# A change to a kernel

A Trainium2 kernel in Tile. Each change is traced through the code before it is run; then its result is given, and at the end why.

## The inputs

From the reference program:

~~~python
D_MODEL = 2048
BATCH = 1
SEQ = 512
DEPTH = 1
SGU_WIDTH = D_MODEL // 2
SGU_CHUNK = 128
SGU_GROUPS = 8
SGU_GROUP_DIM = SGU_WIDTH // SGU_GROUPS
HY_WIDTH = D_MODEL // 2
HY_ORDER = 2
HY_SHORT = 3
HY_EMB = 33
HY_BANDS = (HY_EMB - 1) // 2
HY_FILTER_HIDDEN = 64
HY_DIRS = 2
HY_DECAY_TARGET = 1e-2
HY_FAST_DECAY = 0.3
HY_SLOW_DECAY = 1.5
HY_FILTER_INIT_SCALE = 0.05
N_BRANCHES = 2
D_FF = 4 * D_MODEL
IN_WIDTH = 2 * SGU_WIDTH + (HY_ORDER + 1) * HY_WIDTH + N_BRANCHES * D_MODEL
N_MOD = 6
DEEPNORM_ALPHA = (2.0 * DEPTH) ** 0.25
DEEPNORM_BETA = (8.0 * DEPTH) ** -0.25
LN_EPS = 1e-5
kernel_name = "hybrid_gmlp_hyena_deepnorm_adaln_block"
~~~

The reference program's inputs, by name, type and shape:

~~~text
x: float32 [1, 512, 2048]
c: float32 [1, 2048]
w_ada: float32 [1, 2048, 12288]
b_ada: float32 [1, 12288]
w_in: float32 [1, 2048, 9216]
b_in: float32 [1, 9216]
sgu_ln_g: float32 [1, 1024]
sgu_ln_b: float32 [1, 1024]
sgu_w: float32 [1, 8, 128, 128]
sgu_b: float32 [1, 8, 128]
hy_conv_w: float32 [1, 3, 3072]
hy_conv_b: float32 [1, 3072]
hy_w1: float32 [1, 33, 64]
hy_b1: float32 [1, 64]
hy_w2: float32 [1, 64, 64]
hy_b2: float32 [1, 64]
hy_freq: float32 [1, 64]
hy_w3: float32 [1, 64, 4096]
hy_skip: float32 [1, 2, 1024]
w_branch_a: float32 [1, 1024, 2048]
w_branch_b: float32 [1, 1024, 2048]
w_o: float32 [1, 2048, 2048]
b_o: float32 [1, 2048]
ln1_g: float32 [1, 2048]
ln1_b: float32 [1, 2048]
w_m1: float32 [1, 2048, 8192]
b_m1: float32 [1, 8192]
w_m2: float32 [1, 8192, 2048]
b_m2: float32 [1, 2048]
ln2_g: float32 [1, 2048]
ln2_b: float32 [1, 2048]
~~~

## The kernel

This version passes the check below.

~~~python
import math
from contextlib import ExitStack
import numpy as np
import concourse.bass as bass
import concourse.tile as tile
from concourse import mybir
from concourse._compat import with_exitstack
from concourse.masks import make_identity
F32 = mybir.dt.float32
F32R = mybir.dt.float32r
AF = mybir.ActivationFunctionType
OP = mybir.AluOpType
PSUM = bass.MemoryType.PSUM
DRAM = bass.MemoryType.DRAM
P = 128
D = 2048
L = 512
KC = D // P
W = 1024
FF = 8192
SLAB = 8
NSLAB = FF // (SLAB * P)
HID = 64
EMB = 33
LN_EPS = 1e-5
ALPHA = 2.0 ** 0.25
N2 = 2 * L
TWO_PI = 2.0 * math.pi
C1 = 6.28125
C2 = float(np.float32(np.round((TWO_PI - C1) * 2.0 ** 21) / 2.0 ** 21))
C3 = float(np.float32(TWO_PI - C1 - C2))
MAGIC = 1.5 * 2.0 ** 23
@with_exitstack
def block_kernel(ctx: ExitStack, tc: tile.TileContext, t):
    nc = tc.nc
    const = ctx.enter_context(tc.tile_pool(name="const", bufs=1))
    heap = ctx.enter_context(tc.tile_pool(name="heap", bufs=39))
    actp = ctx.enter_context(tc.tile_pool(name="actp", bufs=KC))
    wts = ctx.enter_context(tc.tile_pool(name="wts", bufs=3))
    small = ctx.enter_context(tc.tile_pool(name="small", bufs=2))
    dram = ctx.enter_context(tc.tile_pool(name="dram", bufs=1, space=DRAM))
    psum = ctx.enter_context(tc.tile_pool(name="psum", bufs=8, space=PSUM))
    ALL = slice(0, L)
    HALVES = slice(0, L // 2), slice(L // 2, L)
    def slot(name, dt=F32):
        return heap.tile([P, 512], dt, name=name, tag="slot")
    def slot_pair(name):
        return slot(name + "h", F32R), slot(name + "l", F32R)
    def act_pair(kc):
        both = actp.tile([P, 1024], F32R, name=f"act{kc}", tag="act")
        return both[:, 0:512], both[:, 512:1024]
    def bank(name):
        return psum.tile([P, 512], F32, name=name, tag="bank")
    def f32(ap):
        return ap.bitcast(F32)
    def load(dst, src):
        nc.sync.dma_start(dst, src)
        return dst
    def split(src, hi, lo):
        nc.scalar.copy(hi, src)
        nc.vector.tensor_tensor(lo, src, f32(hi), op=OP.subtract)
    def blocks():
        w_in, w_o, w1, w2 = t["w_in"], t["w_o"], t["w_m1"], t["w_m2"]
        for kp in range(8):
            for cg in (4, 5):
                yield w_in, cg, kp
        def groups():
            for cg in (6, 7, 8, 9, 14):
                yield w_in, cg
            for cg in range(4):
                if cg < 3:
                    yield w_in, 15 + cg
                yield t["w_b"], cg
            for cg in (2, 3, 10, 0, 1):
                yield w_in, cg
            for cg in range(4):
                yield t["w_a"], cg
                if cg < 3:
                    yield w_in, 11 + cg
            for cg in (0, 1, 2, 3, 2, 3):
                yield w_o, cg
            for s in range(NSLAB):
                n = SLAB // 4
                for cg in range(n) if s else (0, 1, 0, 1):
                    yield w1, s * n + cg
                for cg in (0, 1, 2, 3) if s < NSLAB - 1 else (0, 1, 2, 3, 2, 3):
                    yield w2, s * 4 + cg
        for w, cg in groups():
            for kp in range(w.shape[1]):
                yield w, cg, kp
    class Weights:
        def __init__(self):
            self.blocks = blocks()
            self.raw, self.ready, self.ahead, self.done = [], [], 1, False
        def load(self):
            w, cg, kp = next(self.blocks, (None, 0, 0))
            if w is None:
                self.done = True
                return
            raw = wts.tile([P, 1024], F32, name="wraw", tag="wraw")
            load(raw, w[cg, kp])
            self.raw.append((raw, (w.name, cg, kp)))
        def prepare(self):
            while self.raw and len(self.ready) <= self.ahead:
                raw, what = self.raw.pop(0)
                hi = wts.tile([P, 1024], F32R, name="whi", tag="whi")
                lo = wts.tile([P, 1024], F32R, name="wlo", tag="wlo")
                split(raw, hi, lo)
                self.ready.append((hi, lo, what))
                self.load()
        def take(self, w, cg, kp):
            self.prepare()
            hi, lo, what = self.ready.pop(0)
            assert what == (w.name, cg, kp), (what, w.name, cg, kp)
            return hi, lo
    weights = Weights()
    background = []
    def dense_steps(out, w, cg, pairs, act, tok=ALL, by_token=False, stages=None, tail=False):
        n = tok.stop - tok.start
        full = [bank(f"d{i}") for i in range(4)]
        out.extend(b[:, :n] for b in full)
        def products(i, kp, hi, lo):
            for j in range(2):
                kc = 2 * kp + j
                ah, al = act[kc]
                first, last = kc == 0, kc == 2 * pairs - 1
                if by_token:
                    s = slice(i * P, (i + 1) * P)
                    c = slice(512 * j, 512 * (j + 1))
                    terms = (ah[:, s], hi[:, c]), (ah[:, s], lo[:, c]), (al[:, s], hi[:, c])
                else:
                    s = slice(512 * j + i * P, 512 * j + (i + 1) * P)
                    terms = (hi[:, s], ah[:, tok]), (hi[:, s], al[:, tok]), (lo[:, s], ah[:, tok])
                for m, (a, b) in enumerate(terms):
                    nc.tensor.matmul(out[i], a, b, start=first and m == 0, stop=last and m == 2)
                if not tail or kp < pairs - 2:
                    yield
        kept = []
        for kp in range(pairs):
            hi, lo = weights.take(w, cg, kp)
            if tail and kp >= pairs - 2:
                kept.append((kp, hi, lo))
                if len(kept) == 2:
                    for i in range(4):
                        for k_ in kept:
                            for _ in products(i, *k_):
                                pass
                        for f in (stages or {}).get("tail", ()) if i == 1 else ():
                            f()
            else:
                live = [products(i, kp, hi, lo) for i in range(4)]
                for _ in range(2):
                    for g in live:
                        next(g)
            for f in (stages or {}).get(kp, ()):
                f()
            if background:
                background.pop(0)()
            yield
    def dense(*args, **kw):
        out = []
        for _ in dense_steps(out, *args, **kw):
            pass
        return out
    def rstd_of(var):
        ve, sd, y, q, r = (small.tile(list(var.shape), F32, name=f"rs{k}", tag=f"rs{k}") for k in range(5))
        nc.vector.tensor_scalar(ve, var, 0.0, LN_EPS, op0=OP.max, op1=OP.add)
        nc.scalar.activation(sd, ve, AF.Sqrt)
        nc.vector.reciprocal(y, sd)
        nc.vector.tensor_mul(q, y, y)
        nc.vector.tensor_mul(q, q, ve)
        nc.vector.tensor_scalar(q, q, -0.5, 1.5, op0=OP.mult, op1=OP.add)
        nc.vector.tensor_mul(r, y, q)
        return r
    def cload(name, shape):
        return load(const.tile(list(shape), F32, name="c_" + name), t[name])
    hw1 = cload("hw1", (EMB, HID))
    featT = load(slot("featT")[:EMB], t["featT"])
    hcol = cload("hcol", (HID, 3))
    hw2 = cload("hw2", (HID, HID))
    bada = cload("bada", (P, 6, KC))
    cond = const.tile([P, D], F32, name="cond")
    for h in range(4):
        c_ = slice(512 * h, 512 * (h + 1))
        load(cond[:, c_], t["c"][:, c_].broadcast_to([P, 512]))
    ident = const.tile([P, P], F32, name="ident")
    make_identity(nc, ident)
    inv_d = const.tile([P, 1], F32, name="inv_d")
    nc.vector.memset(inv_d, 1.0 / D)
    mean4 = const.tile([P, P], F32, name="mean4")
    nc.vector.memset(mean4, 1.0 / 512.0)
    dots = const.tile([P, 6, KC, 2], F32, name="dots")
    mod = const.tile([P, 6, KC], F32, name="mod")
    class Modulation:
        def __init__(self, order, room=lambda: 0):
            self.order, self.raw, self.room = [(m, kc, h) for m, kc in order for h in range(2)], [], room
        def load(self):
            early = sum(r[0] for r in self.raw)
            more = early < min(self.room(), 8)
            if self.order and (more or len(self.raw) - early < 3):
                m, kc, h = self.order.pop(0)
                if more:
                    raw = actp.tile([P, 1024], F32, name="araw", tag="act")
                else:
                    raw = wts.tile([P, 1024], F32, name="araw", tag="araw")
                load(raw, t["ada"][m, kc, h])
                self.raw.append((more, raw, m, kc, h))
        def step(self):
            _, raw, m, kc, h = self.raw.pop(0)
            nc.vector.scalar_tensor_tensor(raw, raw, 1.0, cond[:, 1024 * h:1024 * (h + 1)], op0=OP.mult,
                                           op1=OP.mult, accum_out=dots[:, m, kc, h:h + 1])
            if len(self.raw) < 8:
                self.load()
    def mod_sum(m, kc):
        nc.vector.tensor_tensor(mod[:, m, kc], dots[:, m, kc, 0], dots[:, m, kc, 1], op=OP.add)
        nc.vector.tensor_tensor(mod[:, m, kc], mod[:, m, kc], bada[:, m, kc], op=OP.add)
    spec = dram.tile([2, 2, 4, 2, P, 512], F32, name="spec")
    hfb = const.tile([HID, 2], F32, name="hfb")
    nc.vector.tensor_scalar(hfb, hcol[:, 0:2], hcol[:, 2:3], None, op0=OP.mult)
    class Sine:
        def __init__(self, w, x, hid, out):
            self.out = out[:HID]
            ps = bank("flt")
            nc.tensor.matmul(ps[:HID], w, x, start=True, stop=True)
            nc.scalar.activation(self.out, ps[:HID], AF.Identity, bias=hfb[:, hid:hid + 1], scale=hcol[:, 2:3])
        def finish(self):
            s, k = self.out, slot("sine_k")[:HID]
            nc.vector.tensor_scalar(k, s, 1.0 / TWO_PI, MAGIC, op0=OP.mult, op1=OP.add)
            nc.vector.tensor_scalar(k, k, -MAGIC, None, op0=OP.add)
            for c in (C1, C2, C3):
                nc.vector.scalar_tensor_tensor(s, k, -c, s, op0=OP.mult, op1=OP.add)
            nc.vector.tensor_scalar(s, s, math.pi, -math.pi, op0=OP.min, op1=OP.max)
            nc.scalar.activation(s, s, AF.Sin)
            return s
    def table(name, tiles):
        out = [load(slot(name), t[name][i]) for i in range(tiles)]
        def columns(k):
            return out[k // 4][:, k % 4 * P:(k % 4 + 1) * P]
        return columns
    class Forward:
        def __init__(self, src, cs):
            self.src, self.cs = src, cs
        def minus(self, out, a, b):
            if self.cs:
                nc.vector.scalar_tensor_tensor(out, a, -1.0, b, op0=OP.mult, op1=OP.add)
            else:
                nc.vector.tensor_tensor(out, a, b, op=OP.subtract)
        def even(self):
            ee = bank("f_ee")
            nc.tensor.matmul(ee, fc(4 * self.cs), self.src[0], start=True, stop=True)
            self.e0, self.ea = slot("bf_e0"), slot("bf_ea")
            nc.scalar.copy(self.e0, ee)
            self.eo = bank("f_eo")
            nc.tensor.matmul(self.eo, fc(4 * self.cs + 1), self.src[2], start=True, stop=True)
        def odd(self):
            self.o = []
            for cols in ((2, 3), (6, 8)) if self.cs == 0 else ((6, 7), (2, 9)):
                o = bank("f_o")
                for i, k in enumerate(cols):
                    nc.tensor.matmul(o, fc(k), self.src[2 * i + 1], start=(i == 0), stop=(i == 1))
                self.o.append(o)
        def sums(self, tiles):
            nc.vector.tensor_tensor(self.ea, self.e0, self.eo, op=OP.add)
            self.minus(self.e0, self.e0, self.eo)
            for half, e in enumerate((self.ea, self.e0)):
                o = self.o[half]
                nc.vector.tensor_tensor(tiles[half], e, o, op=OP.add)
                self.minus(tiles[2 + half], e, o)
    PARTS = [(o, hf, cs) for o, hf in ((1, 1), (1, 0), (0, 0), (0, 1)) for cs in range(2)]
    class Filters:
        def __init__(self):
            self.one = Sine(hw1, featT, 0, slot("sine"))
            self.a2 = slot("sine")
            nc.gpsimd.memset(self.a2[HID:], 0.0)
            nc.gpsimd.memset(self.a2[HID:HID + 1, 0:1], 1.0)
            self.src, self.raw, self.stores, self.kept, self.win = [], [], [], {}, []
        def middle(self):
            self.two = Sine(hw2, self.one.finish(), 1, self.a2)
        def ready(self):
            self.two.finish()
            self.a2 = self.a2.rearrange("h (p k) -> h k p", k=4)
        def fetch(self, n):
            o, hf, cs = PARTS[n]
            if cs == 0:
                w = [slot("w3") for _ in range(2)]
                for d in range(2):
                    load(w[d][:HID], t["w3"][o, hf, d])
                both = slot("w3p")
                load(both[HID:HID + 1], t["skip"][o, hf:hf + 1])
                self.raw.append((w, both))
            if n in (0, 2):
                for i in (2, 3) if hf else (0, 1):
                    self.win.append(load(actp.tile([P, 1024], F32, name="win", tag="act"), t["win"][i]))
        def mixed(self, n):
            if n % 2 == 0:
                self.w, self.sum = self.raw.pop(0)
                wf, wb = (w[:HID] for w in self.w)
                nc.gpsimd.tensor_tensor(self.sum[:HID], wf, wb, op=OP.add)
                nc.gpsimd.tensor_tensor(wf, wf, wb, op=OP.subtract)
        def taps(self, n):
            hf, cs = PARTS[n][1:]
            k, w = (HID, self.w[0]) if cs else (HID + 1, self.sum)
            src = []
            for cl in range(4):
                ps = bank("flt")
                nc.tensor.matmul(ps, self.a2[:k, cl, :], w[:k], start=True, stop=True)
                x = slot("flt")
                nc.scalar.copy(x, ps)
                win = self.win[2 * (1 - hf) + cl // 2][:, cl % 2 * 512:(cl % 2 + 1) * 512]
                nc.gpsimd.tensor_tensor(x, x, win, op=OP.mult)
                src.append(x)
            self.src.append(src)
        def store(self):
            for dst, x in self.stores:
                nc.sync.dma_start(dst, x)
            self.stores = []
        def transform(self, n):
            o, hf, cs = PARTS[n]
            sp = [slot("spec") for _ in range(4)]
            fw = Forward(self.src.pop(0), cs)
            fw.even()
            fw.odd()
            def finish():
                fw.sums(sp)
                if o or hf:
                    self.stores.extend((spec[o, hf, i, cs], sp[i]) for i in range(4))
                else:
                    self.kept[hf, cs] = sp
            return finish
    h1 = []
    def first_input(kc, xt):
        mod_sum(slice(0, 2), kc)
        hi, lo = act_pair(kc)
        sc, sh = mod[:, 1, kc:kc + 1], mod[:, 0, kc:kc + 1]
        nc.scalar.activation(hi, xt, AF.Identity, bias=sh, scale=sc)
        nc.scalar.activation(xt, xt, AF.Identity, bias=sh, scale=sc)
        nc.gpsimd.tensor_tensor(lo, xt, f32(hi), op=OP.subtract)
        h1.append((hi, lo))
    def short_conv(ps, which, hf):
        out = []
        for i in range(4):
            n = 8 * which + 4 * hf + i
            z, y = slot("hz"), slot("hy")
            nc.scalar.activation(z, ps[i], AF.Identity, bias=bin_c[:, 16 + n:17 + n], scale=1.0)
            nc.scalar.activation(y, ps[i], AF.Identity, bias=cb[:, n:n + 1], scale=hcw[:, n, 1:2])
            nc.vector.scalar_tensor_tensor(y[:, 1:], z[:, :L - 1], hcw[:, n, 0:1], y[:, 1:],
                                           op0=OP.mult, op1=OP.add)
            nc.vector.scalar_tensor_tensor(y[:, :L - 1], z[:, 1:], hcw[:, n, 2:3], y[:, :L - 1],
                                           op0=OP.mult, op1=OP.add)
            out.append(y)
        return out
    flt = Filters()
    silu = [slot("silu") for _ in range(4)]
    quarters = [cond[:, 512 * h:512 * (h + 1)] for h in range(4)]
    for s_, c_ in zip(silu, quarters):
        nc.scalar.activation(s_, c_, AF.Sigmoid)
    ada = Modulation(((m, kc) for kc in range(KC) for m in range(2)), lambda: KC - 2 - len(h1) - (4 if flt.win else 0))
    for _ in range(3):
        ada.load()
    flt.fetch(0)
    flt.middle()
    for s_, c_ in zip(silu, quarters):
        nc.vector.tensor_tensor(c_, c_, s_, op=OP.mult)
    for m in (1, 4):
        nc.vector.tensor_scalar(bada[:, m], bada[:, m], 1.0, None, op0=OP.add)
    flt.ready()
    xt = []
    def x_load():
        if len(xt) < KC:
            xt.append(load(slot("xT"), t["xT"][len(xt)]))
    def x_chunk():
        x_load()
        for _ in range(4):
            ada.step()
        first_input(len(h1), xt[len(h1)])
    x_load()
    fc = table("fwd", 3)
    for _ in range(5):
        ada.load()
    flt.mixed(0)
    flt.taps(0)
    flt.mixed(1)
    for n in range(8):
        if n == 0:
            flt.fetch(2)
        if n < 5:
            flt.fetch(n + 3)
        if n < 7:
            flt.taps(n + 1)
        if n < 6:
            flt.mixed(n + 2)
        sums = flt.transform(n)
        x_chunk()
        if n == 0:
            x_chunk()
        if n < 7:
            flt.store()
        sums()
        if 4 <= n < 7:
            weights.load()
        if n == 6:
            weights.prepare()
    flt.win = []
    weights.ahead = 2
    ps_v = [], []
    two = [dense_steps(ps, t["w_in"], 4 + i, 8, h1) for i, ps in enumerate(ps_v)]
    yv = []
    for kp in range(8):
        if kp < 7:
            weights.prepare()
            x_chunk()
        for i, group in enumerate(two):
            next(group)
            if kp == 7:
                next(group, None)
                yv.append(short_conv(ps_v[i], 0, i))
        if kp == 1:
            bin_c = cload("bin", (P, 72))
            hcw = cload("hcw", (P, 24, 4))
            cb = const.tile([P, 24], F32, name="cb")
        if kp == 4:
            nc.vector.tensor_tensor(cb, hcw[:, :, 1], bin_c[:, 16:40], op=OP.mult)
            nc.vector.tensor_tensor(cb, cb, hcw[:, :, 3], op=OP.add)
    flt.store()
    def to_tokens(src, cl, dst):
        ps = bank("tr")
        for i in range(4):
            nc.tensor.transpose(ps[:, i * P:(i + 1) * P], src[i].rearrange("c (p k) -> c k p", k=4)[:, cl, :], ident)
        x = slot("tok")
        nc.scalar.copy(x, ps)
        dst.append(x)
    class Conv:
        def __init__(self, o, hf):
            self.o, self.hf, self.u, self.c, self.s, self.k = o, hf, [], [], [], []
        def odd(self):
            self.fw = [Forward(self.u, cs) for cs in range(2)]
            got = []
            for cs in range(2):
                one, three, x, y = bank("f_1"), bank("f_3"), slot("odd"), slot("odd")
                nc.tensor.matmul(three, fc(4 * cs + 3), self.u[3], start=True, stop=True)
                nc.scalar.copy(x, three)
                nc.tensor.matmul(one, fc(4 * cs + 2), self.u[1], start=True, stop=True)
                nc.vector.tensor_tensor(y, one, x, op=OP.add)
                nc.vector.tensor_tensor(x, one, x, op=OP.subtract)
                got.append((y, x))
            (ca, sb), (sa, cb) = got
            self.fw[0].o, self.fw[1].o = (ca, cb), (sa, sb)
        def even(self, cs):
            fw, out = self.fw[cs], (self.c, self.s)[cs]
            fw.even()
            out.extend([slot("fw"), slot("fw"), *fw.o])
            fw.sums(out)
        def fetch(self, i):
            if self.o or self.hf:
                self.k.append([load(slot("spec"), spec[self.o, self.hf, i, cs]) for cs in range(2)])
            else:
                self.k.append([flt.kept[self.hf, cs][i] for cs in range(2)])
        def times(self, i):
            ck, sk = self.k[i]
            c_, s_, x = self.c[i], self.s[i], slot("prod")
            nc.vector.tensor_tensor(x, s_, sk, op=OP.mult)
            nc.vector.tensor_tensor(sk, c_, sk, op=OP.mult)
            nc.vector.tensor_tensor(c_, c_, ck, op=OP.mult)
            nc.vector.tensor_tensor(s_, s_, ck, op=OP.mult)
            nc.vector.tensor_tensor(c_, c_, x, op=OP.subtract)
            nc.vector.tensor_tensor(s_, s_, sk, op=OP.add)
        def fold(self, part):
            def both(a, b):
                s = slot("sum")
                nc.vector.tensor_tensor(s, a, b, op=OP.add)
                nc.vector.tensor_tensor(a, a, b, op=OP.subtract)
                return s, a
            if part < 2:
                x = (self.c, self.s)[part]
                a, am = both(x[0], x[2])
                b, bm = both(x[1], x[3])
            if part == 0:
                self.ce, self.co = both(a, b)
                self.ca, self.cb = am, bm
            elif part == 1:
                self.so, self.se = both(am, bm)
                self.sa, self.sb = a, b
            else:
                x1, x3 = both(self.ca, self.sb)
                y1, y3 = both(self.sa, self.cb)
                self.y = (self.ce, self.se), (x1, y1), (self.co, self.so), (x3, y3)
    COLUMN = 0, 2, 1, 3
    def inverse(y, cl, gate, dst):
        ps = bank("inv")
        for cs in range(2):
            nc.tensor.matmul(ps, ic(4 * cs + COLUMN[cl]), y[cl][cs], start=(cs == 0), stop=(cs == 1))
        nc.vector.tensor_tensor(gate, ps, gate, op=OP.mult)
        dst.append(gate)
    Bp = []
    def inverse_T(conv, i, gate):
        s = slice(i * P, (i + 1) * P)
        ps = bank("inv2")
        for cl in range(4):
            for cs in range(2):
                nc.tensor.matmul(ps[:, cl * P:(cl + 1) * P], conv.y[cl][cs][:, s], ic(4 * cs + COLUMN[cl]),
                                 start=(cs == 0), stop=(cs == 1))
        g = gate.rearrange("c (p k) -> c p k", k=4)
        nc.vector.tensor_tensor(g, ps.rearrange("c (k p) -> c p k", k=4), g, op=OP.mult)
        bh, bl = slot_pair("B")
        split(gate, bh, bl)
        Bp.append((bh, bl))
    def do(f, *args):
        return lambda: f(*args)
    c1, c2 = [Conv(0, hf) for hf in range(2)], [Conv(1, hf) for hf in range(2)]
    xg = [], []
    def into(conv, src):
        return {1: [do(to_tokens, src, cl, conv.u) for cl in range(2)],
                2: [do(to_tokens, src, cl, conv.u) for cl in range(2, 4)],
                3: [do(conv.odd)], 4: [do(conv.even, 0), do(conv.fetch, 0)], 5: [do(conv.even, 1), do(conv.fetch, 1)],
                6: [do(conv.times, 0), do(conv.fetch, 2)], 7: [do(conv.times, 1), do(conv.fetch, 3)]}
    def between(conv):
        return {0: [do(conv.times, 2)], 1: [do(conv.times, 3)], 2: [do(conv.fold, 0)], 3: [do(conv.fold, 1)],
                4: [do(conv.fold, 2)]}
    def out_of(conv, gate, dst, after):
        return {1: [do(to_tokens, gate, cl, dst) for cl in range(2)],
                2: [do(to_tokens, gate, cl, dst) for cl in range(2, 4)],
                3: [lambda: [inverse(conv.y, cl, dst[cl], got) for cl in (0, 2)]],
                4: [lambda: [inverse(conv.y, cl, dst[cl], got) for cl in (1, 3)], lambda: after.u.extend(dst)],
                6: [do(after.odd)], 7: [do(after.even, 0)]}
    def merged(*parts):
        out = {}
        for p_ in parts:
            for k, v in p_.items():
                out.setdefault(k, []).extend(v)
        return out
    got = []
    yx0 = short_conv(dense(t["w_in"], 6, 8, h1, stages=into(c1[0], yv[0])), 1, 0)
    yx1 = short_conv(dense(t["w_in"], 7, 8, h1, stages=merged(between(c1[0]), into(c1[1], yv[1]))), 1, 1)
    ic = table("inv", 2)
    def last(conv):
        return {1: [do(conv.even, 1), do(conv.fetch, 0)], 2: [do(conv.times, 0), do(conv.fetch, 1)],
                3: [do(conv.times, 1), do(conv.fetch, 2)], 4: [do(conv.times, 2), do(conv.fetch, 3)],
                5: [do(conv.times, 3)], 6: [do(conv.fold, 0)], 7: [do(conv.fold, 1), do(conv.fold, 2)]}
    def back(conv, gates, first):
        return {first + i: [do(inverse_T, conv, i, gates[i])] for i in range(4)}
    x20 = short_conv(dense(t["w_in"], 8, 8, h1, stages=merged(
        between(c1[1]), out_of(c1[0], yx0, xg[0], c2[0]))), 2, 0)
    x21 = short_conv(dense(t["w_in"], 9, 8, h1, stages=merged(last(c2[0]), out_of(c1[1], yx1, xg[1], c2[1]))), 2, 1)
    ada = Modulation((m, kc) for m in (2, 4, 3, 5) for kc in range(KC))
    def gate(branch, cg, stages=None):
        ps = dense(t["w_in"], 10 + 4 * branch + cg, 8, h1, stages=stages)
        out = []
        for i in range(4):
            n = 40 + 16 * branch + 4 * cg + i
            s_ = slot("sg")
            nc.scalar.activation(s_, ps[i], AF.Sigmoid, bias=bin_c[:, n:n + 1], scale=1.0)
            out.append(s_)
        return out
    gates = [gate(1, 0, merged(last(c2[1]), back(c2[0], x20, 2)))]
    for _ in range(3):
        ada.load()
    background.extend([ada.step] * 96 + [lambda: (ada.step(), ada.step())] * 16)
    mix = []
    for cg in range(4):
        if cg < 3:
            gates.append(gate(1, cg + 1, back(c2[1], x21, 1) if cg == 0 else None))
        sg = gates.pop(0)
        ps = dense(t["w_b"], cg, 4, Bp)
        for i in range(4):
            nc.vector.tensor_tensor(sg[i], sg[i], ps[i], op=OP.mult)
            mix.append(sg[i])
    zv = [[None, None] for _ in range(4)]
    mv = const.tile([P, 4, 2], F32, name="mv")
    st = const.tile([P, 4, 2, 6], F32, name="st")
    for hf in range(2):
        bb = load(slot("bvb"), t["b_v"][hf:hf + 1].broadcast_to([P, 512]))
        ps = dense(t["w_in"], 2 + hf, 8, h1, by_token=True)
        for i in range(4):
            zv[i][hf] = slot(f"zv{i}{hf}")
            nc.vector.tensor_tensor(zv[i][hf], ps[i], bb, op=OP.add)
        for i in range(4):
            nc.scalar.activation(zv[i][hf], zv[i][hf], AF.Gelu)
        for i in range(4):
            nc.vector.bn_stats(st[:, i, hf], zv[i][hf])
    def normed():
        for i in range(4):
            nc.vector.bn_aggr(mv[:, i], st[:, i])
        return rstd_of(mv[:, :, 1])
    def norm_rows(hf):
        return [load(slot("sln"), t[n][hf:hf + 1].broadcast_to([P, 512])) for n in ("sgu_g", "sgu_lb")]
    def norm(hf, i):
        (lg, lb), z = ln_rows[hf], zv[i][hf]
        nc.vector.tensor_scalar(z, z, mv[:, i, 0:1], rv[:, i:i + 1], op0=OP.subtract, op1=OP.mult)
        nc.vector.tensor_tensor(z, z, lg, op=OP.mult)
        nc.vector.tensor_tensor(z, z, lb, op=OP.add)
    def rows(hf):
        sgu_rows[hf] = load(slot("sw"), t["sgu_w"][hf]), load(slot("sb"), t["sgu_b"][hf:hf + 1].broadcast_to([P, 512]))
    def spatial(hf, k, out):
        sw, sb = sgu_rows[hf]
        s = slice(k * P, (k + 1) * P)
        ps = bank("mix")
        for i in range(4):
            nc.tensor.matmul(ps[:, i * P:(i + 1) * P], zv[i][hf][:, s], sw[:, s], start=True, stop=True)
        m_ = slot("mixed")
        nc.vector.tensor_tensor(m_.rearrange("c (n q) -> c n q", n=4), ps.rearrange("c (n q) -> c n q", n=4),
                                sb[:, None, s].to_broadcast([P, 4, P]), op=OP.add)
        out.append(m_)
    Ap = []
    mixed = [], []
    sgu_rows = [None, None]
    rv = normed()
    ln_rows = [norm_rows(hf) for hf in range(2)]
    stages = {1 + i: [do(norm, 0, i)] for i in range(4)}
    stages.update({5: [do(norm, 1, 0)], 6: [do(norm, 1, 1), do(rows, 0)], 7: [do(norm, 1, 2), do(norm, 1, 3)]})
    sg = gate(0, 0, stages)
    for hf in range(2):
        stages = {k: [do(spatial, k // 3, i, mixed[k // 3]) for i in (2 * (k % 3) - 2, 2 * (k % 3) - 1)]
                  for k in (1, 2, 4, 5)} if hf == 0 else {}
        if hf == 0:
            stages[3] = [do(rows, 1)]
        ps = dense(t["w_in"], hf, 8, h1, stages=stages)
        for i in range(4):
            u, n = slot("u"), 4 * hf + i
            nc.scalar.activation(u, ps[i], AF.Gelu, bias=bin_c[:, n:n + 1], scale=1.0)
            nc.vector.tensor_tensor(mixed[hf][i], mixed[hf][i], u, op=OP.mult)
        for u in mixed[hf]:
            Ap.append(slot_pair("A"))
            split(u, *Ap[-1])
    mp = []
    def parts(kc):
        hi, lo = act_pair(kc)
        split(mix[kc], hi, lo)
        mp.append((hi, lo))
    for cg in range(4):
        if cg:
            sg = gate(0, cg)
        ps = dense(t["w_a"], cg, 4, Ap,
                   stages={k: [do(parts, 3 * k + j) for j in range(3)] for k in range(4)} if cg == 3 else None)
        for i in range(4):
            m_ = mix[4 * cg + i]
            nc.vector.tensor_tensor(sg[i], sg[i], ps[i], op=OP.mult)
            nc.vector.tensor_tensor(m_, m_, sg[i], op=OP.add)
    assert not background
    for m in (2, 4, 3, 5):
        mod_sum(m, slice(0, KC))
    for kc in range(12, KC):
        parts(kc)
    class Norm:
        def __init__(self):
            self.s, self.s2, self.shift = slot("ln_s"), slot("ln_s2"), slot("ln_k")
            self.rs, self.mr = slot("ln_r"), slot("ln_m")
            self.rest = []
        def first(self, chunks):
            tot = slot("ln_t")
            nc.vector.tensor_tensor(tot, chunks[0], chunks[1], op=OP.add)
            for c_ in chunks[2:]:
                nc.vector.tensor_tensor(tot, tot, c_, op=OP.add)
            ps = bank("ln_shift")
            nc.tensor.matmul(ps, mean4, tot, start=True, stop=True)
            nc.scalar.copy(self.shift, ps)
        def shifted(self, c_):
            nc.vector.tensor_tensor(c_, c_, self.shift, op=OP.subtract)
        def add(self, chunks, fresh=False, tok=ALL):
            s, s2 = self.s[:, tok], self.s2[:, tok]
            sq = []
            for c_ in chunks:
                sq.append(s2 if fresh and not sq else slot("ln_sq")[:, tok])
                nc.scalar.activation(sq[-1], c_, AF.Square)
            for i, c_ in enumerate(chunks):
                if fresh and i == 0:
                    nc.gpsimd.tensor_copy(s, c_)
                else:
                    nc.gpsimd.tensor_tensor(s, s, c_, op=OP.add)
                    nc.vector.tensor_tensor(s2, s2, sq[i], op=OP.add)
        def add_last(self, chunks, tok):
            for c_ in chunks:
                sq = slot("ln_sq")[:, tok]
                nc.scalar.activation(sq, c_, AF.Square)
                self.rest.append((c_, sq))
        def sums(self, tok):
            ps = bank("ln_ps")
            for k, acc in enumerate((self.s, self.s2)):
                for i in range(2):
                    c0 = tok.start + i * P
                    parts = [acc[:, c0:c0 + P]] + [x[k][:, i * P:(i + 1) * P] for x in self.rest]
                    for j, x in enumerate(parts):
                        nc.tensor.matmul(ps[:, 2 * k + i:2 * k + i + 1], x, inv_d, start=(j == 0),
                                         stop=(j == len(parts) - 1))
            self.rest = []
            v, m = (small.tile([P, 2], F32, name=f"ln_{k}", tag=f"ln_{k}") for k in "vm")
            nc.vector.tensor_copy(m, ps[:, 0:2])
            nc.vector.tensor_mul(v, m, m)
            nc.vector.tensor_tensor(v, ps[:, 2:4], v, op=OP.subtract)
            r = rstd_of(v)
            nc.vector.scalar_tensor_tensor(m, m, -1.0, r, op0=OP.mult, op1=OP.mult)
            self.cols = r, m
        def spread(self, tok):
            ps = bank("ln_b")
            for k, src in enumerate(self.cols):
                for i in range(2):
                    c0 = (2 * k + i) * P
                    nc.tensor.matmul(ps[:, c0:c0 + P], src[:, i:i + 1].to_broadcast([P, P]), ident,
                                     start=True, stop=True)
            nc.scalar.copy(self.rs[:, tok], ps[:, 0:256])
            nc.scalar.copy(self.mr[:, tok], ps[:, 256:512])
        def scale(self, x, tok):
            nc.vector.tensor_tensor(x, x, self.rs[:, tok], op=OP.mult)
        def move(self, x, tok, eng):
            eng.tensor_tensor(x, x, self.mr[:, tok], op=OP.add)
    warm = small.tile([P, 1], F32, name="warm", tag="warm")
    nc.scalar.activation(warm, inv_d, AF.Sqrt)
    cols = cload("cols", (P, 6, KC))
    bm1 = cload("bm1", (P, FF // P))
    b_o, ln1_g, ln1_b, b_m2, ln2_g, ln2_b = (cols[:, i] for i in range(6))
    lnc = const.tile([P, 5, KC], F32, name="lnc")
    gbo, a2, s2, ag, ab = (lnc[:, i] for i in range(5))
    g1, sc2, sh2, g2 = mod[:, 2], mod[:, 4], mod[:, 3], mod[:, 5]
    nc.vector.tensor_mul(gbo, g1, b_o)
    nc.vector.tensor_mul(a2, ln1_g, sc2)
    nc.vector.tensor_mul(s2, ln1_b, sc2)
    nc.vector.tensor_tensor(s2, s2, sh2, op=OP.add)
    nc.vector.tensor_scalar(ag, ln1_g, ALPHA, None, op0=OP.mult)
    nc.vector.tensor_mul(ab, g2, b_m2)
    nc.vector.scalar_tensor_tensor(ab, ln1_b, ALPHA, ab, op0=OP.mult, op1=OP.add)
    r1 = []
    ln1 = Norm()
    def residual_load(cg):
        r1.extend(load(slot("xr"), t["xT"][n]) for n in range(4 * cg, 4 * cg + 4))
    def residual(n):
        nc.scalar.activation(r1[n], r1[n], AF.Identity, bias=gbo[:, n:n + 1], scale=ALPHA)
    def add_to(ln, ps, gate_, cg, count, tok=ALL, last=False):
        xs = [r1[n][:, tok] for n in range(4 * cg, 4 * cg + 4)]
        for i, x in enumerate(xs):
            nc.vector.scalar_tensor_tensor(x, ps[i], gate_[:, 4 * cg + i:4 * cg + i + 1], x, op0=OP.mult, op1=OP.add)
        if last:
            ln.add_last(xs, tok)
        elif count:
            ln.add(xs, tok=tok)
    def first_group(ln):
        ln.first(r1[:4])
        for x in r1[:4]:
            ln.shifted(x)
        ln.add(r1[:4], True)
    h2 = []
    def normal_1(k, tok):
        ln1.scale(r1[k][:, tok], tok)
        ln1.move(r1[k][:, tok], tok, nc.gpsimd)
    def second_input(k, tok, between=None):
        if k == len(h2):
            h2.append(act_pair(k))
        x = r1[k][:, tok]
        hi, lo = (h[:, tok] for h in h2[k])
        h = slot("h2")[:, tok]
        nc.gpsimd.tensor_scalar(h, x, a2[:, k:k + 1], s2[:, k:k + 1], op0=OP.mult, op1=OP.add)
        nc.scalar.activation(hi, x, AF.Identity, bias=s2[:, k:k + 1], scale=a2[:, k:k + 1])
        if between is not None:
            normal_1(between, tok)
        nc.vector.tensor_tensor(lo, h, f32(hi), op=OP.subtract)
    def normal_both(k, tok):
        if k < 2:
            normal_1(k, tok)
        else:
            second_input(k - 2, tok, k if k < KC else None)
    def spread_over(step, tok, first, k0=0, k1=KC, n=2):
        return {first + i // n: [do(step, k0 + j, tok) for j in range(i, min(i + n, k1 - k0))]
                for i in range(0, min(k1 - k0, n * (8 - first)), n)}
    def prepare(cg, k):
        return {k: [do(residual, 4 * cg + i) for i in range(4)],
                k + 1: [do(ln1.shifted, r1[4 * cg + i]) for i in range(4)] if cg else []}
    w_o = t["w_o"]
    residual_load(0)
    add_to(ln1, dense(w_o, 0, 8, mp, stages=merged(prepare(0, 4), {5: [do(residual_load, 1)]})), g1, 0, False)
    add_to(ln1, dense(w_o, 1, 8, mp, stages=merged(
        {1: [do(first_group, ln1)]}, prepare(1, 2), {5: [do(residual_load, 2)]})), g1, 1, True)
    tok_0, tok_1 = HALVES
    for tok in HALVES:
        for cg in (2, 3):
            stages = {}
            if tok is tok_0:
                stages = prepare(cg, 2)
                if cg == 2:
                    stages[5] = [do(residual_load, 3)]
            elif cg == 2:
                stages = merged({1: [do(ln1.sums, tok_0)], 2: [do(ln1.spread, tok_0)]},
                                spread_over(normal_1, tok_0, 3, n=4))
            else:
                stages = spread_over(second_input, tok_0, 1)
            add_to(ln1, dense(w_o, cg, 8, mp, tok, stages=stages, tail=cg == 3), g1, cg, True, tok)
    def hidden(ps, n0, f, tok=ALL):
        for i in range(4):
            n = n0 + i
            if len(f) <= i + n0 % SLAB:
                f.append(slot_pair("f"))
            fh, fl = (x[:, tok] for x in f[i + n0 % SLAB])
            r = slot("relu")[:, tok]
            nc.scalar.activation(r, ps[i], AF.Relu, bias=bm1[:, n:n + 1], scale=1.0)
            nc.scalar.activation(fh, r, AF.Square)
            nc.vector.tensor_tensor(r, r, r, op=OP.mult)
            nc.vector.tensor_tensor(fl, r, f32(fh), op=OP.subtract)
    def skip_path(k, _):
        nc.gpsimd.tensor_scalar(r1[k], r1[k], ag[:, k:k + 1], ab[:, k:k + 1], op0=OP.mult, op1=OP.add)
    def normal_2(k, tok):
        if k < KC:
            ln2.scale(r1[k][:, tok], tok)
        if 0 <= k - 1 < KC:
            ln2.move(r1[k - 1][:, tok], tok, nc.vector if k % 3 == 0 else nc.gpsimd)
        if k >= 2:
            x = r1[k - 2][:, tok]
            nc.scalar.activation(x, x, AF.Identity, bias=ln2_b[:, k - 2:k - 1], scale=ln2_g[:, k - 2:k - 1])
            nc.sync.dma_start(t["out"][k - 2][:, tok], x)
    w1, w2 = t["w_m1"], t["w_m2"]
    n1 = SLAB // 4
    for s in range(NSLAB):
        f = []
        if s:
            for cg in range(n1):
                hidden(dense(w1, s * n1 + cg, 8, h2), SLAB * s + 4 * cg, f)
        else:
            plans = [merged({0: [do(second_input, k, tok_0) for k in (14, 15)], 1: [do(ln1.sums, tok_1)],
                             2: [do(ln1.spread, tok_1)]}, spread_over(normal_both, tok_1, 4, 0, 8)),
                     spread_over(normal_both, tok_1, 0, 8, KC + 2), None, spread_over(skip_path, None, 0)]
            for i, stages in enumerate(plans):
                hidden(dense(w1, i % 2, 8, h2, HALVES[i // 2], stages=stages), 4 * (i % 2), f, HALVES[i // 2])
        if s < NSLAB - 1:
            for cg in range(4):
                add_to(None, dense(w2, 4 * s + cg, SLAB // 2, f), g2, cg, False)
            continue
        ln2 = Norm()
        def part(cg, tok=ALL, stages=None, last=False):
            ps = dense(w2, 4 * s + cg, SLAB // 2, f, tok, stages=stages, tail=cg == 3)
            add_to(ln2, ps, g2, cg, cg > 0, tok, last)
        def shift(*cgs):
            return [do(ln2.shifted, r1[n]) for cg in cgs for n in range(4 * cg, 4 * cg + 4)]
        early, late = HALVES
        part(0)
        part(1, stages={1: [do(first_group, ln2)] + shift(1), 2: shift(2), 3: shift(3)})
        part(2, early)
        part(3, early)
        part(2, late, {1: [do(ln2.sums, early)], 3: [do(ln2.spread, early)] + [do(normal_2, k, early) for k in range(2)]})
        part(3, late, {k: [do(normal_2, i, early) for i in range(4 * k + 2, 4 * k + 6)] for k in range(4)}, True)
        ln2.sums(late)
        ln2.spread(late)
        for k in range(KC + 2):
            normal_2(k, late)
def _transforms():
    k, p = np.arange(128), np.arange(128)
    def angles(cl):
        return math.pi * (((2 * k[None, :] + 1) * (4 * p + cl)[:, None]) % (2 * N2)) / N2
    cols = [fn(angles(cl)) for fn in (np.cos, np.sin) for cl in (0, 2, 1, 3)]
    fwd = np.zeros((3, 128, 512), np.float32)
    inv = np.zeros((2, 128, 512), np.float32)
    for i, m in enumerate(cols + [-cols[7], -cols[3]]):
        fwd[i // 4, :, i % 4 * 128:(i % 4 + 1) * 128] = m
        if i < 8:
            inv[i // 4, :, i % 4 * 128:(i % 4 + 1) * 128] = m.T / L
    return fwd, inv
def _features():
    f = np.float32
    tt = np.linspace(0.0, 1.0, L).astype(f)[:, None]
    omega = f(2.0 * math.pi) * np.arange(L, dtype=f)[:, None] / f(L)
    bands = np.linspace(1e-4, (EMB - 1) // 2 - 1, (EMB - 1) // 2).astype(f)[None, :]
    arg = (bands * omega).astype(f)
    feats = np.concatenate([tt, np.cos(arg), -np.sin(arg)], axis=-1).astype(f)
    lo, hi = math.log(1e-2) / 1.5, math.log(1e-2) / 0.3
    deltas = np.abs(np.linspace(lo, hi, W)).astype(f)[None, :]
    win = np.exp((-tt * deltas).astype(f)).astype(f)
    return np.ascontiguousarray(feats.T), win
def _blocks(w, pairs_last=True):
    k, n = w.shape
    a = w.reshape(k // 256, 2, 128, n // 512, 512).transpose(3, 0, 2, 1, 4)
    return np.ascontiguousarray(a).reshape(n // 512, k // 256, 128, 1024)
def _layout(x, c, w_ada, b_ada, w_in, b_in, sgu_ln_g, sgu_ln_b, sgu_w, sgu_b,
            hy_conv_w, hy_conv_b, hy_w1, hy_b1, hy_w2, hy_b2, hy_freq, hy_w3, hy_skip,
            w_branch_a, w_branch_b, w_o, b_o, ln1_g, ln1_b,
            w_m1, b_m1, w_m2, b_m2, ln2_g, ln2_b):
    con = np.ascontiguousarray
    col = lambda v: con(v.reshape(-1, 128).T)
    feats, win = _features()
    fwd, inv = _transforms()
    a = {}
    a["c"] = con(c)
    a["featT"], a["fwd"], a["inv"] = feats, fwd, inv
    a["win"] = con(win.reshape(128, 2, 2, 2, 512).transpose(3, 1, 0, 2, 4)).reshape(4, 128, 1024)
    a["hw1"], a["hw2"] = con(hy_w1[0]), con(hy_w2[0])
    a["hcol"] = con(np.stack([hy_b1[0], hy_b2[0], hy_freq[0]], axis=1))
    a["w3"] = con(hy_w3[0].reshape(HID, 2, 2, 2, 512).transpose(2, 3, 1, 0, 4))
    a["skip"] = con(hy_skip[0].reshape(2, 2, 512))
    a["xT"] = con(x[0].T).reshape(KC, 128, L)
    a["ada"] = con(w_ada[0].T.reshape(6, KC, 128, 2, 1024).transpose(0, 1, 3, 2, 4))
    a["bada"] = con(b_ada[0].reshape(6, KC, 128).transpose(2, 0, 1))
    a["w_in"] = _blocks(w_in[0])
    a["bin"] = col(b_in[0])
    a["b_v"] = con(b_in[0][W:2 * W]).reshape(2, 512)
    cw = np.concatenate([hy_conv_w[0], hy_conv_b[0][None]], axis=0)
    a["hcw"] = con(cw.reshape(4, 24, 128).transpose(2, 1, 0))
    a["sgu_g"], a["sgu_lb"] = con(sgu_ln_g[0]).reshape(2, 512), con(sgu_ln_b[0]).reshape(2, 512)
    a["sgu_w"] = con(sgu_w[0].reshape(2, 4, 128, 128).transpose(0, 3, 1, 2)).reshape(2, 128, 512)
    a["sgu_b"] = con(sgu_b[0]).reshape(2, 512)
    a["w_a"], a["w_b"], a["w_o"] = _blocks(w_branch_a[0]), _blocks(w_branch_b[0]), _blocks(w_o[0])
    vecs = np.stack([b_o[0], ln1_g[0], ln1_b[0], b_m2[0], ln2_g[0], ln2_b[0]])
    a["cols"] = con(vecs.reshape(6, KC, 128).transpose(2, 0, 1))
    a["w_m1"], a["bm1"] = _blocks(w_m1[0]), col(b_m1[0])
    m2 = w_m2[0].reshape(NSLAB, SLAB // 2, 2, 128, 4, 512).transpose(0, 4, 1, 3, 2, 5)
    a["w_m2"] = con(m2).reshape(NSLAB * 4, SLAB // 2, 128, 1024)
    return a
def kernel(**inputs):
    import concourse.bacc as _bacc
    from concourse.bass_utils import run_bass_kernel_spmd as _run
    arrays = _layout(**{k: np.asarray(v) for k, v in inputs.items()})
    nc = _bacc.Bacc("TRN2", target_bir_lowering=False, num_devices=1)
    t, feed = {}, {}
    for name, a in arrays.items():
        feed[f"in_{name}"] = a
        t[name] = nc.dram_tensor(f"in_{name}", a.shape, mybir.dt.from_np(a.dtype), kind="ExternalInput").ap()
    t["out"] = nc.dram_tensor("out_0", (KC, 128, L), F32, kind="ExternalOutput").ap()
    with tile.TileContext(nc) as tc:
        with tc.manual_schedule():
            block_kernel(tc, t)
    r = _run(nc, [feed], core_ids=[0])
    return np.ascontiguousarray(np.asarray(r.results[0]["out_0"]).reshape(D, L).T)[None]
~~~

## The check

Each version is built for the chip and then run in the instruction-level simulator with its race detector on. The run must end, and the outputs must be finite and agree with the reference within bounds. A version can fail by a data race, a semaphore race, a deadlock, NaN or inf, wrong values, a read of memory that it has not written, or a refusal by the build. The simulator fills memory that was never written with NaN and refuses most reads of bytes that still belong to an earlier tile. Tile gives a tile its slot at its first write; tiles of one tag take their slots in the order in which the code first writes them, while other ready work may be reordered; a deadlock over slots is found when the kernel is built. The race detector takes semaphore waits and drains, with what follows from them, as order. Queue order serves between TensorE's matmuls and transposes, except in the row-tile case below; on another engine it does not order a compute instruction's write after an earlier compute instruction's read, whatever the distance. It also counts as data races, when nothing orders them, two engines on one PSUM bank and 32-partition quadrant, reads included; two matmuls from different row tiles of one tiling mode into one bank and quadrant; and two Pool instructions in which different Q7 cores both read or both write the same 16 partitions, the cores being counted from each operand's start partition. A wait on an engine's compute instruction covers its earlier compute instructions. Most reads of SBUF or PSUM bytes last written under another tensor's name are refused, padding included.

## Change 1, to the kernel above

~~~diff
--- before.py
+++ after.py
@@ -83,7 +83,7 @@
                 n = SLAB // 4
                 for cg in range(n) if s else (0, 1, 0, 1):
                     yield w1, s * n + cg
-                for cg in (0, 1, 2, 3) if s < NSLAB - 1 else (0, 1, 2, 3, 2, 3):
+                for cg in (0, 1, 2, 3):
                     yield w2, s * 4 + cg
         for w, cg in groups():
             for kp in range(w.shape[1]):
@@ -91,7 +91,8 @@
     class Weights:
         def __init__(self):
             self.blocks = blocks()
-            self.raw, self.ready, self.ahead, self.done = [], [], 1, False
+            self.raw, self.ready, self.kept, self.used = [], [], {}, set()
+            self.ahead, self.done = 1, False
         def load(self):
             w, cg, kp = next(self.blocks, (None, 0, 0))
             if w is None:
@@ -100,17 +101,25 @@
             raw = wts.tile([P, 1024], F32, name="wraw", tag="wraw")
             load(raw, w[cg, kp])
             self.raw.append((raw, (w.name, cg, kp)))
+        def tiles(self, what):
+            if what[0] == t["w_m2"].name and what[1] >= NSLAB * 4 - 2:
+                both = [actp.tile([P, 1024], F32R, name="wkeep", tag="act") for _ in range(2)]
+                self.kept[what] = both
+                return both
+            return [wts.tile([P, 1024], F32R, name=n, tag=n) for n in ("whi", "wlo")]
         def prepare(self):
             while self.raw and len(self.ready) <= self.ahead:
                 raw, what = self.raw.pop(0)
-                hi = wts.tile([P, 1024], F32R, name="whi", tag="whi")
-                lo = wts.tile([P, 1024], F32R, name="wlo", tag="wlo")
+                hi, lo = self.tiles(what)
                 split(raw, hi, lo)
                 self.ready.append((hi, lo, what))
                 self.load()
         def take(self, w, cg, kp):
+            if (w.name, cg, kp) in self.used:
+                return self.kept[w.name, cg, kp]
             self.prepare()
             hi, lo, what = self.ready.pop(0)
+            self.used.update(k for k in self.kept if k == what)
             assert what == (w.name, cg, kp), (what, w.name, cg, kp)
             return hi, lo
     weights = Weights()
@@ -653,8 +662,8 @@
             ps = bank("ln_shift")
             nc.tensor.matmul(ps, mean4, tot, start=True, stop=True)
             nc.scalar.copy(self.shift, ps)
-        def shifted(self, c_):
-            nc.vector.tensor_tensor(c_, c_, self.shift, op=OP.subtract)
+        def shifted(self, c_, eng=nc.vector):
+            eng.tensor_tensor(c_, c_, self.shift, op=OP.subtract)
         def add(self, chunks, fresh=False, tok=ALL):
             s, s2 = self.s[:, tok], self.s2[:, tok]
             sq = []
@@ -812,8 +821,9 @@
                 hidden(dense(w1, s * n1 + cg, 8, h2), SLAB * s + 4 * cg, f)
         else:
             plans = [merged({0: [do(second_input, k, tok_0) for k in (14, 15)], 1: [do(ln1.sums, tok_1)],
-                             2: [do(ln1.spread, tok_1)]}, spread_over(normal_both, tok_1, 4, 0, 8)),
-                     spread_over(normal_both, tok_1, 0, 8, KC + 2), None, spread_over(skip_path, None, 0)]
+                             2: [do(ln1.spread, tok_1)]}, spread_over(normal_both, tok_1, 3, 0, 5, 1)),
+                     spread_over(normal_both, tok_1, 0, 5, 13, 1),
+                     spread_over(normal_both, tok_1, 0, 13, KC + 2, 1), spread_over(skip_path, None, 0)]
             for i, stages in enumerate(plans):
                 hidden(dense(w1, i % 2, 8, h2, HALVES[i // 2], stages=stages), 4 * (i % 2), f, HALVES[i // 2])
         if s < NSLAB - 1:
@@ -824,15 +834,15 @@
         def part(cg, tok=ALL, stages=None, last=False):
             ps = dense(w2, 4 * s + cg, SLAB // 2, f, tok, stages=stages, tail=cg == 3)
             add_to(ln2, ps, g2, cg, cg > 0, tok, last)
-        def shift(*cgs):
-            return [do(ln2.shifted, r1[n]) for cg in cgs for n in range(4 * cg, 4 * cg + 4)]
+        def shift(cg, eng=nc.vector):
+            return [do(ln2.shifted, r1[n], eng) for n in range(4 * cg, 4 * cg + 4)]
         early, late = HALVES
         part(0)
-        part(1, stages={1: [do(first_group, ln2)] + shift(1), 2: shift(2), 3: shift(3)})
-        part(2, early)
+        part(1, stages={1: [do(first_group, ln2)], 2: shift(1), 3: shift(2, nc.gpsimd)})
+        part(2, early, {0: shift(3, nc.gpsimd)})
         part(3, early)
-        part(2, late, {1: [do(ln2.sums, early)], 3: [do(ln2.spread, early)] + [do(normal_2, k, early) for k in range(2)]})
-        part(3, late, {k: [do(normal_2, i, early) for i in range(4 * k + 2, 4 * k + 6)] for k in range(4)}, True)
+        part(2, late, merged({1: [do(ln2.sums, early)], 2: [do(ln2.spread, early)]}, spread_over(normal_2, early, 3, n=4)))
+        part(3, late, {k: [do(normal_2, i, early) for i in range(4 * k + 4, min(4 * k + 8, KC + 2))] for k in range(4)}, True)
         ln2.sums(late)
         ln2.spread(late)
         for k in range(KC + 2):
~~~

### Trace

**Step 1. Hunks.**
- `blocks()`: the last slab now yields w2 column groups 28 to 31 once each instead of 28, 29, 30, 31, 30, 31.
- `Weights.__init__`: adds `kept` and `used`.
- `tiles`/`prepare`/`take`: w_m2 blocks with `cg >= 30` go into pool `actp`, tag "act"; a repeated take returns them.
- `Norm.shifted`: gains an engine argument.
- `plans`: normalisation of `tok_1` runs at one chunk per stage, over three dense calls.
- `shift`, `part(1)`, `part(2, early)`: chunks 8 to 15 are shifted on `nc.gpsimd`, and later.
- `part(2, late)`, `part(3, late)`: the spread and the `normal_2` steps are moved.

**Step 2. Does the block stream match the takes?**
NSLAB = 8192 / 1024 = 8, so the threshold is 30. Slab 7 takes 28 in `part(0)`, 29 in `part(1)`, 30 and 31 early, then 30 and 31 late.
For (w_m2, 30, 0), the first take finds `used` empty, calls `prepare`, pops the triple, and adds the key because `kept` holds it.
The late take finds the key and returns a two-element list, which unpacks as `hi, lo`. It pops nothing.
Block (31, 3) is the last in the generator and the last popped. For s < 7 the yields are unchanged, and slab 0 still yields w1 as 0, 1, 0, 1 for its four dense calls. The `assert what == ...` holds throughout.
The name test uses `t["w_m2"].name` against `w.name` of the same object, and w1 groups carry another name.

**Step 3. Do 16 kept tiles fit in `actp`?**
Groups 30 and 31 have four blocks each, with two tiles per block: 16 tiles. The pool has `bufs=KC` = 16 slots, and every act tile is [P, 1024] of 4 bytes, so no space is added.
The preceding owners are the 16 `h2` tiles, last read by `dense(w1, 15, ...)` in slab 7.
When is the first wkeep written? With `ahead` = 2, taking block n prepares through n+2. Block (30, 0) is the eighth after (28, 0), so it is prepared at the take of (29, 2) in `part(1)`. All w1 matmuls precede that in the code, and none waits on a later split.
Each wkeep tile therefore waits only on TensorE reads already issued. No seventeenth tile is requested, so none of the kept ones has to be released before its late reads.

**Step 4. Are the kept operands legal?**
They are F32R, filled by the same `split` (ScalarE copy into hi, VectorE subtract into lo) as whi and wlo. Slices such as `hi[:, s]` reach 1024 columns, which the tile has. Both full widths are written before the first matmul, and nothing rewrites them.

**Step 5. Do the new plans cover every chunk?**
`spread_over(normal_both, tok_1, 3, 0, 5, 1)` runs i = 0..4, giving stages 3..7 with k = 0..4.
The second call gives stages 0..7 with k = 5..12. The third gives stages 0..4 with k = 13..17.
All 18 values run once, starting after `ln1.spread` at stage 2.

**Step 6. Does dense call 2 read `h2` before it is written?**
It runs on `HALVES[1]`, and pair kp reads chunks 2kp and 2kp+1 in the late columns. A stage runs after its pair's products.
`normal_both(k)` calls `second_input(k - 2)`. By the end of plan 1, k = 12, so chunks 0..10 exist. Plan 2 then writes 11 after pair 0, 12 after pair 1, 13 after pair 2, 14 after pair 3 and 15 after pair 4.
Chunk 11 is first read at pair 5, 12 and 13 at pair 6, 14 and 15 at pair 7. Each write is at least three pairs ahead in program order, so Tile records it as a true read-after-write.
Earlier dense calls read only `tok_0` columns, disjoint from these writes.
`skip_path` overwrites `r1` in plan 3, after chunk 15's last reader at plan 2 stage 4.

**Step 7. Heap pressure while ln1 lives longer.**
During plan 2 the live slots are `r1` 16, `f` 16 (8 pairs), and `rs` and `mr` 2. That makes 34 of 39. `s`, `s2` and `shift` have seen their last reader by plan 0. The temporaries "h2" and "relu" have five slots to rotate in.

**Step 8. Shifts in the last slab.**
`first_group` at stage 1 writes `self.shift`. `shift(1)` at stage 2 handles r1[4..7] before the `add_to` that ends `part(1)`. `shift(2, nc.gpsimd)` at stage 3 handles 8..11, before the `part(2, early)` update. `shift(3, nc.gpsimd)` at stage 0 of `part(2, early)` handles 12..15, before `part(3, early)` adds.
Every chunk is shifted once, over both halves, before its squares enter the sums.
`self.shift` is a heap slot copied out of PSUM by `nc.scalar.copy`, so the Pool operands are all SBUF. The Trainium skill's GPSIMD page says Pool cannot touch PSUM, and this form does not. All operands start at partition 0, so each Q7 core keeps its own 16 partitions, and cross-engine order on `r1` is a tile dependency.

**Step 9. Heap slots with `shift` alive longer.**
At the end of `part(1)`: 16 + 16 + `s`, `s2`, `shift` = 35, since `rs` and `mr` have no first write yet. `add` takes four "ln_sq" tiles, reaching 39 exactly.
In `part(2, late)`, 16 + 16 + `s`, `s2`, `rs`, `mr` = 36 plus four gives 40, one over. The fourth square must wait for the first's release, which needs a VectorE add that needs only `sq[0]` and `s2`. That is no cycle between engines. The demand is the same as before the change, because `spread` preceded this `add` there too.

**Step 10. Does `spread_over(normal_2, early, 3, n=4)` lose chunks?**
It creates stages 3, 4, 5 and 6, yet `part` passes `SLAB // 2` = 4 pairs, so only stage 3 (k = 0..3) runs. Are 4 to 15 lost?
`part(3, late)` has ranges 4..7, 8..11, 12..15 and `min(20, 18)` giving 16, 17. Together k = 0..17 each run once, so the unused entries duplicate nothing.
The sequence is sums at stage 1, spread at 2, first scale at 3. `normal_2` touches early columns only, while the late `add_to` touches late ones.

**Step 11. Tail handling.**
For cg = 3, pairs 2 and 3 stay in a local list named `kept` until pair 3. Their tiles are wkeep slots with no competing claimant, so holding them blocks nothing. Extra PSUM demand is nil: sums and spread still use one bank each beside the dense banks.

**Step 12. Weighing.**
The riskiest new access is the late read of kept weights in `actp`. It is closed by the count of 16 tiles in 16 slots, with `h2` last read before (29, 2). The next riskiest is chunk 11 to 15 production inside the dense call that reads them, closed by the stage arithmetic. The heap peaks leave a small residual risk. The forecast is a pass.

Verdict before the run: it passes the check (chance of passing: 90 in 100).

### Result

The version passed the check.

## Why change 1 passed

A near version read memory that it had not written, or went out of bounds:

~~~text
RuntimeError: Attempt to read data for sbuf tensor act3_9478 (id: 1383) accessed memory that's potentially conflicting with
  - act3_7784 (line 50, id: 1177)
~~~

From that version to this one:

~~~diff
--- before.py
+++ after.py
@@ -822,7 +822,7 @@
         else:
             plans = [merged({0: [do(second_input, k, tok_0) for k in (14, 15)], 1: [do(ln1.sums, tok_1)],
-                             2: [do(ln1.spread, tok_1)]}, spread_over(normal_both, tok_1, 3, 0, 7, 1)),
-                     spread_over(normal_both, tok_1, 0, 7, 15, 1),
-                     spread_over(normal_both, tok_1, 0, 15, KC + 2, 1), spread_over(skip_path, None, 0)]
+                             2: [do(ln1.spread, tok_1)]}, spread_over(normal_both, tok_1, 3, 0, 5, 1)),
+                     spread_over(normal_both, tok_1, 0, 5, 13, 1),
+                     spread_over(normal_both, tok_1, 0, 13, KC + 2, 1), spread_over(skip_path, None, 0)]
             for i, stages in enumerate(plans):
                 hidden(dense(w1, i % 2, 8, h2, HALVES[i // 2], stages=stages), 4 * (i % 2), f, HALVES[i // 2])
~~~

The riskiest place is the spreading of `normal_both` over `tok_1`. `spread_over` steps through `range(0, min(k1 - k0, n * (8 - first)), n)`, so work that does not fit before stage 8 is dropped silently. With `3, 0, 5, 1` the limit is min(5, 5) = 5: k = 0..4. The next calls give min(8, 8) = 8, k = 5..12, and min(5, 8) = 5, k = 13..17. All 18 values run once.

The near version asked for `3, 0, 7, 1`. There min(7, 5) = 5, so k = 0..4 ran, and the next call began at 7. The values k = 5 and 6 never ran, and with them `second_input` for chunks 3 and 4 on `tok_1`. The late columns of `act3` and `act4` were therefore unwritten when `dense(w1, 0, ...)` on `HALVES[1]` read them. The message names `act3`, the first of the two; its older `act3_7784` is likely the `mp` tile of that name in the slot.

Here chunks 0..10 are written before that dense call and 11..15 after pairs 0..4, while chunk 11 is first read at pair 5 and chunk 15 at pair 7. The cap is in the code; the refusal of bytes written under another tensor's name is a stated rule of the check, shown by the message.

On a chip. No chip run of this version is shown, and a pass in the simulator leaves that open.

The trace in hindsight. The forecast was right. Steps 5 and 6 decided it: step 5 recounts k = 0..17 with no gap, and step 6 places every late write before its reader. Step 5 does not state that the cap min(5, 5) is met exactly, but its counts stand. The pass agrees with step 9's argument that a 40th demand on 39 slots makes no cycle, and it settles the small residual risk that step 12 left on the heap peaks.

To carry over. When work is redistributed over stages by a helper that caps its range, compute the cap for each call and check that the next call starts where the last one really ended, not where its arguments say.
